# A change to a kernel

A Trainium2 kernel in Tile for eight cores. Each change is traced through the code before it is run; then its result is given, and at the end why.

## The inputs

From the reference program:

~~~python
D_MODEL = 2048
BATCH = 1
SEQ = 256
DEPTH = 1
N_META = 16
CHUNK = 64
MIX_WIDTH = D_MODEL
GLA_WIDTH = MIX_WIDTH // 2
POOL_WIDTH = MIX_WIDTH - GLA_WIDTH
GLA_HEADS = 4
GLA_DV = GLA_WIDTH // GLA_HEADS
GLA_DK = GLA_DV // 2
GLA_KW = GLA_HEADS * GLA_DK
GATE_RANK = 16
GATE_TAU = 16.0
POOL_WINDOWS = (2, 4, 8, 16)
POOL_GROUPS = len(POOL_WINDOWS)
POOL_GC = POOL_WIDTH // POOL_GROUPS
D_FF = 4 * D_MODEL
EPS = 1e-6
SPLIT_POINTS = (
    GLA_KW,
    2 * GLA_KW,
    2 * GLA_KW + GLA_WIDTH,
    2 * GLA_KW + 2 * GLA_WIDTH,
    2 * GLA_KW + 2 * GLA_WIDTH + GATE_RANK,
)
D_IN = 2 * GLA_KW + 2 * GLA_WIDTH + GATE_RANK + POOL_WIDTH
kernel_name = "hybrid_gla_multiscale_pool_meta"
_drawn_inputs = setup_float32
def setup_float32(seed: int = 0) -> dict:
    key = jax.random.key(0)
    ks = jax.random.split(key, 16)
    f32 = jnp.float32
    nrm = lambda k, shape, s: jax.random.normal(k, shape, f32) * s
    return {
        "x": nrm(ks[0], (BATCH, SEQ, D_MODEL), 1.0),
        "meta_tokens": nrm(ks[1], (N_META, D_MODEL), 1.0),
        "norm1_w": 1.0 + nrm(ks[2], (DEPTH, D_MODEL), 0.02),
        "w_in": nrm(ks[3], (DEPTH, D_MODEL, D_IN), D_MODEL ** -0.5),
        "gate_w2": nrm(ks[4], (DEPTH, GATE_RANK, GLA_KW), GATE_RANK ** -0.5),
        "gate_b": nrm(ks[5], (DEPTH, GLA_KW), 0.1),
        "gla_norm_w": 1.0 + nrm(ks[6], (DEPTH, GLA_DV), 0.02),
        "pool_w": nrm(ks[7], (DEPTH, POOL_GROUPS, POOL_GC, POOL_GC), POOL_GC ** -0.5),
        "pool_scale": 1.0 + nrm(ks[8], (DEPTH, POOL_WIDTH), 0.1),
        "w_out": nrm(ks[9], (DEPTH, MIX_WIDTH, D_MODEL), MIX_WIDTH ** -0.5),
        "norm2_w": 1.0 + nrm(ks[10], (DEPTH, D_MODEL), 0.02),
        "mlp_w1": nrm(ks[11], (DEPTH, D_MODEL, D_FF), D_MODEL ** -0.5),
        "mlp_w2": nrm(ks[12], (DEPTH, D_FF, D_MODEL), D_FF ** -0.5),
        "final_norm_w": 1.0 + nrm(ks[13], (D_MODEL,), 0.02),
    }
def setup_float32(seed=0):
    import zlib
    import numpy as np
    out = dict(_drawn_inputs(seed))
    spreads = {}
    factors = {'norm1_w': 3.012,
     'gate_b': 3.486,
     'gla_norm_w': 20.308,
     'norm2_w': 10.806,
     'final_norm_w': 21.343,
     'pool_scale': 3.202}
    for name, (base, spread) in spreads.items():
        noise = np.random.default_rng([zlib.crc32(name.encode()), seed]).standard_normal(out[name].shape)
        drawn = base * np.exp(spread * noise) if base else spread * noise
        out[name] = __import__('jax').numpy.asarray(drawn.astype(out[name].dtype))
    for name, factor in factors.items():
        out[name] = (out[name] * factor).astype(out[name].dtype)
    return out
def setup_inputs():
    return {k: jnp.asarray(v).astype(jnp.bfloat16) for k, v in setup_float32(0).items()}
~~~

## The kernel

This version passes the check below.

~~~python
import ml_dtypes
import numpy as np
from concourse import mybir, bass
F32 = mybir.dt.float32
BF = mybir.dt.bfloat16
I32 = mybir.dt.int32
ALU = mybir.AluOpType
ACTF = mybir.ActivationFunctionType
AX = mybir.AxisListType
GROUPS = [list(range(8))]
EPS = 1e-6
D = 2048
KT = 16
def input_shard_spec():
    ax = ("core_a", "core_b", "hbm")
    head = ("core_a", "core_b")
    return {
        "gate_w2": (None, None, head),
        "gate_b": (None, head),
        "gla_norm_w": (None, "hbm"),
        "pool_w": (None, head, "hbm", None),
        "pool_scale": (None, head),
        "w_out": (None, None, ax),
        "norm2_w": (None, ax),
        "mlp_w1": (None, None, ax),
        "mlp_w2": (None, ax, None),
        "final_norm_w": (ax,),
    }
def _tables():
    ident = np.eye(128, dtype=np.float32)
    causal = (np.arange(128)[:, None] <= np.arange(128)[None, :]).astype(np.float32)
    sel8 = np.zeros((128, 16), np.float32)
    for p in range(128):
        sel8[p, p // 8] = 1.0
    common = np.concatenate([ident, causal, sel8], axis=1)
    per = np.zeros((8, 128, 640), np.float32)
    for pid in range(8):
        w = (2, 4, 8, 16)[pid // 2]
        cur = np.zeros((128, 128), np.float32)
        prev = np.zeros((128, 128), np.float32)
        for t in range(128):
            for u in range(t - w + 1, t + 1):
                if u >= 0:
                    cur[u, t] += 1.0 / w
                else:
                    prev[128 + u, t] += 1.0 / w
            cur[t, t] -= 1.0
        half = pid // 4
        per[pid, :, 128 * half:128 * half + 128] = ident
        per[pid, :, 256:384] = cur
        per[pid, :, 384:512] = prev
        per[pid, 0:16, 512:640] = prev[112:128]
    return common.astype(ml_dtypes.bfloat16), per.astype(ml_dtypes.bfloat16)
def kernel(tc, ins, outs):
    nc = tc.nc
    x, meta, w_in = ins["x"], ins["meta_tokens"], ins["w_in"]
    out = outs[0]
    common_np, per_np = _tables()
    c_tab = nc.inline_tensor(common_np, name="common_table")
    p_tab = nc.inline_tensor(per_np, name="core_table")
    from contextlib import ExitStack
    with ExitStack() as es:
        W = es.enter_context(tc.sbuf_pool(name="w", bufs=1))
        psT = es.enter_context(tc.psum_pool(name="psT", bufs=4))
        psA = es.enter_context(tc.psum_pool(name="psA", bufs=4))
        def sb(shape, dt, name, tag=None):
            return W.tile(shape, dt, name=name, tag=tag or name)
        def pt(shape, dt, name):
            return psT.tile(shape, dt, name=name, tag="T")
        def pa(shape, name):
            return psA.tile(shape, F32, name=name, tag="A")
        NB = 4
        C0 = 192
        NR = [144, 128]
        COL = [0, 144]
        poolG = [sb([128, 8, 256], BF, f"poolG{b}") for b in range(2)]
        glaG = [sb([128, 8, 130], BF, f"glaG{b}") for b in range(2)]
        hG = [sb([128, 8, 258], BF, f"hG{b}") for b in range(2)]
        rG = [[sb([128, 8, 64], BF, f"rG{b}_{j}") for j in range(NB)] for b in range(2)]
        fG = [[sb([128, 8, C0], BF, f"fGa{b}"), sb([128, 8, 260 - C0], BF, f"fGb{b}")] for b in range(2)]
        pA = [sb([128, 8, NR[b]], BF, f"pA{b}") for b in range(2)]
        pB = [sb([128, 8, NR[b]], BF, f"pB{b}") for b in range(2)]
        rA = [sb([128, 8, NR[b]], BF, f"rA{b}") for b in range(2)]
        rB = [sb([128, 8, NR[b]], BF, f"rB{b}") for b in range(2)]
        shared = [t[:] for t in rA + rB + poolG + glaG + hG + rG[0] + rG[1] + fG[0] + fG[1]]
        cc = es.enter_context(tc.collective(replica_groups=GROUPS, shared_outs=shared, sems=22))
        es.enter_context(tc.manual_schedule())
        sems = list(cc.sems)
        def gather(dst, src):
            s = sems.pop()
            inc = cc.remote_dma_broadcast_einops(dst[:].bitcast(I32), src[:].bitcast(I32), remote_sem=s, repeat="R p f -> S p R f")
            cc.wait_inc(s, inc, acquire=[dst[:]])
        def a2a(dst, src):
            s = sems.pop()
            inc = cc.remote_dma_broadcast_einops(dst[:], src[:], remote_sem=s, rearrange="R p S c -> S p R c")
            cc.wait_inc(s, inc, acquire=[dst[:]])
        AHEAD = 3
        stream = []
        def paced(out_, in_):
            d = nc.sync.dma_start(out=out_, in_=in_)
            if len(stream) >= AHEAD:
                tc.add_manual_dep(d.ins, stream[-AHEAD].ins.name,
                                  mybir.DependencyInfo(mybir.DependencyClass.Sync, mybir.DependencyReason.DATA), reason="pace")
            stream.append(d)
        ctab = sb([128, 272], BF, "ctab")
        xb = [sb([128, D], BF, f"x{b}") for b in range(2)]
        xm = sb([16, D], BF, "xm")
        xm8 = sb([128, 256], BF, "xm8")
        n1r = sb([16, 128], BF, "n1r")
        wg = sb([128, KT, 16], BF, "wg")
        win = sb([128, KT, 512], BF, "win")
        gw2 = sb([16, 128], BF, "gw2")
        gbr = sb([1, 128], BF, "gbr")
        vecs = sb([5, 128], BF, "vecs")
        ptab = sb([128, 640], BF, "ptab")
        pw = sb([128, 256], BF, "pw")
        wv = w_in[0].rearrange("(k p) c -> p k c", p=128)
        nc.scalar.dma_start(out=ctab[:], in_=c_tab[:, :])
        nc.scalar.dma_start(out=n1r[:], in_=ins["norm1_w"][0, :].rearrange("(k p) -> k p", p=128))
        nc.scalar.dma_start(out=xm[:], in_=meta[:, :])
        nc.scalar.dma_start(out=xm8[:], in_=meta[:, :].rearrange("r (c f) -> (r c) f", f=256))
        nc.scalar.preload_act_table_set("natural_log_exp_and_others")
        for hf in range(2):
            nc.sync.dma_start(out=xb[0][:, hf * 1024:hf * 1024 + 1024], in_=x[0, 0:128, hf * 1024:hf * 1024 + 1024])
        pid = nc.sync.partition_id()
        col = pid * 512 + (pid + 2) // 8 * 16
        def load_win(k0, k1):
            nc.sync.dma_start(out=win[:, k0:k1, :], in_=wv[:, k0:k1, bass.ds(col, 512)])
        load_win(0, 4)
        nc.sync.dma_start(out=wg[:], in_=wv[:, :, 3072:3088])
        load_win(4, 9)
        nc.sync.dma_start(out=gw2[:], in_=ins["gate_w2"][0, :, :])
        nc.sync.dma_start(out=gbr[:], in_=ins["gate_b"][:, :])
        load_win(9, 14)
        load_win(14, 16)
        nc.sync.dma_start(out=xb[1][:], in_=x[0, 128:256, :])
        nc.sync.dma_start(out=ptab[:], in_=p_tab[bass.ds(pid, 1), :, :].rearrange("a p c -> p (a c)"))
        nc.sync.dma_start(out=pw[:], in_=ins["pool_w"][0, 0, :, :])
        nc.sync.dma_start(out=vecs[0:1, :], in_=ins["gla_norm_w"][:, :])
        nc.sync.dma_start(out=vecs[1:3, :], in_=ins["pool_scale"][0, :].rearrange("(a p) -> a p", p=128))
        nc.sync.dma_start(out=vecs[3:5, :], in_=ins["norm2_w"][0, :].rearrange("(a p) -> a p", p=128))
        wo = sb([128, 16, 256], BF, "wo")
        wov = ins["w_out"][0].rearrange("(k p) c -> p k c", p=128)
        xr = sb([128, 2, 256], BF, "xr")
        fnw = sb([128, 256], BF, "fnw")
        fnws = sb([128, 256], F32, "fnws")
        for k in (8, 12, 0, 4):
            paced(wo[:, k:k + 4], wov[:, k:k + 4])
        paced(xr[:], x[0].rearrange("(b p) c -> p b c", p=128)[:, :, bass.ds(pid * 256, 256)])
        w1 = [sb([128, KT, 256], BF, f"w1_{i}") for i in range(4)]
        w1v = ins["mlp_w1"][0].rearrange("(k p) c -> p k c", p=128)
        for i in range(4):
            for k in range(0, KT, 4):
                paced(w1[i][:, k:k + 4], w1v[:, k:k + 4, i * 256:(i + 1) * 256])
        w2 = [sb([128, 2, D], BF, f"w2_{i}") for i in range(2)]
        w2v = ins["mlp_w2"][0].rearrange("(m p) c -> p m c", p=128)
        def load_w2(i, dst):
            for m in range(2):
                for c in range(0, D, 1024):
                    paced(dst[:, m, c:c + 1024], w2v[:, 2 * i + m, c:c + 1024])
        for i in range(2):
            load_w2(i, w2[i])
        zero = sb([128, 256], BF, "zero")
        nc.gpsimd.memset(zero[:], 0.0)
        def warm(n):
            ps = pt([128, 256], F32, "warm")
            for _ in range(n):
                nc.tensor.matmul(ps[:], zero[:, 0:128], zero[:], start=True, stop=True)
        onesf = sb([128, 128], F32, "onesf")
        nc.gpsimd.memset(onesf[:], 1.0)
        onesb = sb([128, 144], BF, "onesb")
        nc.gpsimd.memset(onesb[:], 1.0)
        epsb = {}
        for n_ in (256, D):
            epsb[n_] = sb([128, 1], F32, f"eps{n_}")
            nc.gpsimd.memset(epsb[n_][:], n_ * EPS)
        sT = [sb([128, 128], BF, f"sT{b}") for b in range(2)]
        for b in range(2):
            nc.gpsimd.memset(sT[b][:], 0.0)
        ident = ctab[:, 0:128]
        identf = sb([128, 128], F32, "identf")
        causal = sb([128, 128], I32, "causal")
        sel8 = sb([128, 16], F32, "sel8")
        nc.gpsimd.tensor_copy(sel8[:], ctab[:, 256:272])
        nc.gpsimd.tensor_copy(identf[:], ident)
        nc.gpsimd.tensor_copy(causal[:], ctab[:, 128:256])
        mI = [ptab[:, 0:128], ptab[:, 128:256]]
        tcur, tprev, tprev16 = ptab[:, 256:384], ptab[:, 384:512], ptab[0:16, 512:640]
        def vec_cols(src, n, name, scale=1.0):
            ps = pt([128, 16], BF, "psvec")
            nc.tensor.transpose(ps[:, 0:n], src[0:n, :], ident[0:n, 0:n])
            t = sb([128, n], F32, name)
            nc.vector.tensor_scalar(out=t[:], in0=ps[:, 0:n], scalar1=scale, scalar2=None, op0=ALU.mult)
            return t
        xT = sb([128, KT, 272], BF, "xT")
        junk = sb([128, D], BF, "junk")
        R = sb([128, 272], F32, "R")
        dg = sb([128, 2, 128], F32, "dg")
        dgm = sb([16, 16], F32, "dgm")
        rstd = [sb([128, 1], F32, f"rstd{b}") for b in range(2)]
        rm = sb([16, 1], F32, "rm")
        def rsq(dst, src, n):
            nc.scalar.activation(dst, src, ACTF.Ln, bias=epsb[n][0:dst.shape[0], :])
            nc.scalar.activation(dst, dst, ACTF.Exp, scale=-0.5)
        def trans_x(b, half):
            ps = pt([128, 8, 128], BF, "psx")
            for k8 in range(8):
                k = half * 8 + k8
                nc.tensor.transpose(ps[:, k8, :], xb[b][:, k * 128:(k + 1) * 128], ident)
            return ps
        def evac_x(b, half, ps, act=False):
            c0 = 16 + 128 * b
            if act:
                for k8 in range(8):
                    nc.scalar.activation(xT[:, 8 * half + k8, c0:c0 + 128], ps[:, k8, :], ACTF.Copy, scale=n1[:, 8 * half + k8:8 * half + k8 + 1])
            else:
                nc.vector.tensor_tensor(out=xT[:, 8 * half:8 * half + 8, c0:c0 + 128], in0=ps[:],
                                        in1=n1[:, 8 * half:8 * half + 8].unsqueeze(2).to_broadcast([128, 8, 128]), op=ALU.mult)
        def stats(b):
            ss = sb([128, 1], F32, f"ss{b}")
            nc.scalar.activation(junk[:], xb[b][:], ACTF.Square, accum_out=ss[:])
            rsq(rstd[b][:], ss[:], D)
        def make_R(b):
            ps = pt([128, 144], F32, "psR")
            nc.vector.tensor_scalar(out=dg[:, b, :], in0=identf[:], scalar1=rstd[b][:], scalar2=None, op0=ALU.mult)
            if b == 0:
                nc.vector.tensor_scalar(out=dgm[:], in0=identf[0:16, 0:16], scalar1=rm[:], scalar2=None, op0=ALU.mult)
                nc.tensor.matmul(ps[:, 0:16], onesf[0:16, :], dgm[:], start=True, stop=True)
                nc.tensor.matmul(ps[:, 16:144], onesf[:], dg[:, 0, :], start=True, stop=True)
                nc.vector.tensor_copy(R[:, 0:144], ps[:])
            else:
                nc.tensor.matmul(ps[:, 0:128], onesf[:], dg[:, 1, :], start=True, stop=True)
                nc.vector.tensor_copy(R[:, 144:272], ps[:, 0:128])
        def proj_mm(ps, b, blk, k0, k1):
            n, c0 = NR[b], COL[b]
            for k in range(k0, k1):
                nc.tensor.matmul(ps[:], win[:, k, blk * 128:blk * 128 + 128], xT[:, k, c0:c0 + n], start=(k == 0), stop=(k == KT - 1))
        def send_proj(b, pss):
            n = NR[b]
            dA = pA[b][:].rearrange("p (i d) c -> p i d c", d=2)
            dB = pB[b][:].rearrange("p (d i) c -> p i d c", d=2)
            for dst in (dA, dB):
                for blk in range(4):
                    src = pss[blk][:].unsqueeze(1).to_broadcast([128, 2, n])
                    if blk % 2 == 0:
                        nc.scalar.copy(dst[:, blk], src)
                    else:
                        nc.vector.tensor_copy(dst[:, blk], src)
                if dst is dA:
                    a2a(rA[b], pA[b])
                else:
                    a2a(rB[b], pB[b])
        nat_m = sb([16, 256], BF, "nat_m")
        nat = [sb([128, 256], BF, f"nat{b}") for b in range(2)]
        def natural(b):
            o = NR[b] - 128
            for dst, r0, r1, rs in ([(nat_m, 0, 16, rm)] if b == 0 else []) + [(nat[b], o, o + 128, rstd[b])]:
                ps = pt([r1 - r0, 2, 128], F32, "psn")
                for vi in range(2):
                    for i in range(2):
                        nc.tensor.matmul(ps[:, vi, :], rB[b][:, 2 + 4 * vi + i, r0:r1], mI[i], start=(i == 0), stop=(i == 1))
                nc.scalar.activation(dst[:], ps[:].rearrange("p a c -> p (a c)"), ACTF.Copy, scale=rs[:])
        QS = 128.0 ** -0.5
        EQ = [sb([128, 128], F32, f"EQ{b}") for b in range(2)]
        EK = [sb([128, 128], F32, f"EK{b}") for b in range(2)]
        sc = [sb([128, 4], F32, f"sc{b}") for b in range(2)]
        Em = sb([128, 16], F32, "Em")
        gT = [sb([16, NR[b]], BF, f"gT{b}") for b in range(2)]
        def gate_proj(b):
            n = NR[b]
            psg = pt([16, 144], F32, "psg")
            for k in range(KT):
                nc.tensor.matmul(psg[:, 0:n], wg[:, k, :], xT[:, k, COL[b]:COL[b] + n], start=(k == 0), stop=(k == KT - 1))
            nc.vector.tensor_tensor(out=gT[b][:], in0=psg[:, 0:n], in1=R[0:16, COL[b]:COL[b] + n], op=ALU.mult)
        def gates(b):
            n = NR[b]
            o = n - 128
            pg = pt([128, 144], F32, "pg")
            nc.tensor.matmul(pg[:, 0:n], gw2[:], gT[b][:], start=True, stop=False)
            nc.tensor.matmul(pg[:, 0:n], gbr[:], onesb[0:1, 0:n], start=False, stop=True)
            ab = sb([128, n], F32, f"ab{b}")
            mn = sb([128, n], F32, f"mn{b}")
            nc.scalar.activation(ab[:], pg[:, 0:n], ACTF.Abs)
            nc.scalar.activation(ab[:], ab[:], ACTF.Exp, scale=-1.0)
            nc.scalar.activation(ab[:], ab[:], ACTF.Ln, bias=1.0)
            nc.vector.tensor_scalar(out=mn[:], in0=pg[:, 0:n], scalar1=0.0, scalar2=None, op0=ALU.min)
            G = sb([128, n], F32, f"G{b}")
            nc.vector.tensor_tensor_scan(out=G[:], data0=mn[:], data1=ab[:], initial=0.0, op0=ALU.add, op1=ALU.subtract)
            Gref = G[:, o + 63:o + 64]
            D_ = sb([128, 128], F32, f"D{b}")
            nc.vector.tensor_scalar(out=D_[:], in0=G[:, o:n], scalar1=Gref, scalar2=None, op0=ALU.subtract)
            E = sb([128, 2, 128], F32, f"E{b}")
            nc.scalar.activation(E[:, 1, :], D_[:], ACTF.Exp, scale=-1.0 / 16)
            nc.scalar.activation(E[:, 0, :], D_[:], ACTF.Exp, scale=1.0 / 16)
            c0 = 16 + 128 * b
            s = sc[b]
            if b == 0:
                G0 = G[:, 15:16]
                nc.vector.tensor_scalar(out=Em[:], in0=G[:, 0:16], scalar1=G0, scalar2=None, op0=ALU.subtract)
                nc.vector.tensor_tensor(out=s[:, 0:1], in0=Gref, in1=G0, op=ALU.subtract)
                nc.vector.tensor_tensor(out=s[:, 1:2], in0=G[:, n - 1:n], in1=Gref, op=ALU.subtract)
                nc.vector.tensor_tensor(out=s[:, 2:3], in0=G[:, n - 1:n], in1=G0, op=ALU.subtract)
                nc.scalar.activation(Em[:], Em[:], ACTF.Exp, scale=-1.0 / 16)
                nc.scalar.activation(s[:, 0:3], s[:, 0:3], ACTF.Exp, scale=1.0 / 16)
            else:
                nc.scalar.activation(s[:, 0:1], Gref, ACTF.Exp, scale=1.0 / 16)
            nc.vector.tensor_tensor(out=EK[b][:], in0=E[:, 1, :], in1=R[:, c0:c0 + 128], op=ALU.mult)
            nc.vector.scalar_tensor_tensor(out=EQ[b][:], in0=E[:, 0, :], scalar=QS, in1=R[:, c0:c0 + 128], op0=ALU.mult, op1=ALU.mult)
            if b == 0:
                nc.vector.tensor_tensor(out=Em[:], in0=Em[:], in1=R[:, 0:16], op=ALU.mult)
        ppay = [sb([128, 256], BF, f"ppay{b}") for b in range(2)]
        cv = [sb([128, 128], BF, f"cv{b}") for b in range(2)]
        def pool_conv(b):
            ps = pt([128, 128], F32, "psc")
            if b == 0:
                nc.tensor.matmul(ps[:], nat_m[:, 128:256], tprev16, start=True, stop=False)
            else:
                nc.tensor.matmul(ps[:], nat[0][:, 128:256], tprev, start=True, stop=False)
            nc.tensor.matmul(ps[:], nat[b][:, 128:256], tcur, start=False, stop=True)
            nc.vector.tensor_copy(cv[b][:], ps[:])
        def pool_mix(b):
            ps2 = pt([128, 2, 128], F32, "psp")
            for dh in range(2):
                nc.tensor.matmul(ps2[:, dh, :], pw[:, dh * 128:(dh + 1) * 128], cv[b][:], start=True, stop=True)
            for dh in range(2):
                nc.scalar.activation(ppay[b][:, dh * 128:(dh + 1) * 128], ps2[:, dh, :], ACTF.Copy, scale=vc[:, 1 + dh:2 + dh])
            gather(poolG[b], ppay[b])
        gpay = [sb([128, 130], BF, f"gpay{b}") for b in range(2)]
        S0 = sb([128, 128], F32, "S0")
        S1 = sb([128, 128], F32, "S1")
        ki = [sb([128, 128], BF, f"ki{b}") for b in range(2)]
        qd = [sb([128, 128], BF, f"qd{b}") for b in range(2)]
        Sb = [sb([128, 128], BF, f"Sb{b}") for b in range(2)]
        ke = sb([128, 16], BF, "ke")
        keT = sb([16, 128], BF, "keT")
        kn = sb([128, 128], BF, "kn")
        rr = [sb([128, 128], F32, f"rr{b}") for b in range(2)]
        er = [sb([128, 128], F32, f"er{b}") for b in range(2)]
        o2 = [sb([128, 128], BF, f"o2{b}") for b in range(2)]
        def gla_scores(b):
            o = NR[b] - 128
            nc.vector.tensor_tensor(out=ki[b][:], in0=rA[b][:, 1, o:o + 128], in1=EK[b][:], op=ALU.mult)
            nc.vector.tensor_tensor(out=qd[b][:], in0=rA[b][:, 0, o:o + 128], in1=EQ[b][:], op=ALU.mult)
            pss = pt([128, 128], F32, "pss")
            nc.tensor.matmul(pss[:], ki[b][:], qd[b][:], start=True, stop=True)
            nc.vector.copy_predicated(sT[b][:], causal[:], pss[:])
        def meta_keys():
            nc.vector.tensor_tensor(out=ke[:], in0=rA[0][:, 1, 0:16], in1=Em[:], op=ALU.mult)
            ps = pt([16, 128], BF, "pske")
            nc.tensor.transpose(ps[:], ke[:], ident)
            nc.vector.tensor_copy(keT[:], ps[:])
        def meta_state():
            ps0 = pt([128, 128], F32, "ps0")
            nc.tensor.matmul(ps0[:], keT[:], nat_m[:, 0:128], start=True, stop=True)
            nc.vector.tensor_scalar(out=Sb[0][:], in0=ps0[:], scalar1=sc[0][:, 0:1], scalar2=None, op0=ALU.mult)
            nc.vector.tensor_scalar(out=S0[:], in0=ps0[:], scalar1=sc[0][:, 2:3], scalar2=None, op0=ALU.mult)
        def gla_o(b):
            pso = pt([128, 128], F32, "pso")
            nc.tensor.matmul(pso[:], nat[b][:, 0:128], sT[b][:], start=True, stop=False)
            nc.tensor.matmul(pso[:], Sb[b][:], qd[b][:], start=False, stop=True)
            return pso
        def next_state():
            pskn = pt([128, 128], BF, "pskn")
            nc.tensor.transpose(pskn[:], ki[0][:], ident)
            nc.vector.tensor_copy(kn[:], pskn[:])
            psd = pt([128, 128], F32, "psd")
            nc.tensor.matmul(psd[:], kn[:], nat[0][:, 0:128], start=True, stop=True)
            nc.vector.scalar_tensor_tensor(out=S1[:], in0=psd[:], scalar=sc[0][:, 1:2], in1=S0[:], op0=ALU.mult, op1=ALU.add)
        def state_in():
            nc.vector.tensor_scalar(out=Sb[1][:], in0=S1[:], scalar1=sc[1][:, 0:1], scalar2=None, op0=ALU.mult)
        def gate_r(b):
            o = NR[b] - 128
            psr = pt([128, 128], F32, "psr")
            for i in range(2):
                nc.tensor.matmul(psr[:], mI[i], rB[b][:, 4 + i, o:o + 128], start=(i == 0), stop=(i == 1))
            c0 = 16 + 128 * b
            nc.vector.tensor_tensor(out=rr[b][:], in0=psr[:], in1=R[:, c0:c0 + 128], op=ALU.mult)
            nc.vector.tensor_scalar(out=er[b][:], in0=rr[b][:], scalar1=-80.0, scalar2=None, op0=ALU.max)
            nc.scalar.activation(er[b][:], er[b][:], ACTF.Exp, scale=-1.0)
            nc.vector.tensor_scalar(out=er[b][:], in0=er[b][:], scalar1=1.0, scalar2=None, op0=ALU.add)
            nc.vector.reciprocal(er[b][:], er[b][:])
            nc.vector.scalar_tensor_tensor(out=rr[b][:], in0=rr[b][:], scalar=glaw[:], in1=er[b][:], op0=ALU.mult, op1=ALU.mult)
        def gla_out(b, pso):
            nc.scalar.activation(o2[b][:], pso[:], ACTF.Square)
            nc.vector.tensor_tensor(out=gpay[b][:, 0:128], in0=pso[:], in1=rr[b][:], op=ALU.mult)
            pq = pt([128, 1], F32, "pq")
            nc.tensor.matmul(pq[:], o2[b][:], onesb[:, 0:1], start=True, stop=True)
            nc.vector.tensor_copy(gpay[b][:, 128:130].bitcast(F32), pq[:])
            gather(glaG[b], gpay[b])
        hres = [sb([128, 256], F32, f"hres{b}") for b in range(2)]
        hpay = [sb([128, 258], BF, f"hpay{b}") for b in range(2)]
        ysb = sb([128, 2, 4, 256], BF, "ysum")
        def wout_pool(b):
            pv = poolG[b][:].rearrange("p (g j) c -> p g j c", j=2)
            nc.vector.tensor_tensor(out=ysb[:, b], in0=pv[:, :, 0, :], in1=pv[:, :, 1, :], op=ALU.add)
            psp = pa([128, 256], "psp2")
            for i in range(8):
                g, dh = i // 2, i % 2
                nc.tensor.matmul(psp[:], ysb[:, b, g, dh * 128:(dh + 1) * 128], wo[:, 8 + i, :], start=(i == 0), stop=(i == 7))
            nc.vector.tensor_tensor(out=hres[b][:], in0=psp[:], in1=xr[:, b, :], op=ALU.add)
        def wout_gla(b):
            h = hres[b]
            ssg = glaG[b][:, :, 128:130].bitcast(F32).rearrange("p (h j) c -> p h (j c)", j=2)
            rh = sb([128, 4], F32, f"rh{b}")
            nc.vector.tensor_tensor(out=rh[:], in0=ssg[:, :, 0], in1=ssg[:, :, 1], op=ALU.add)
            rsq(rh[:], rh[:], 256)
            for hp in range(2):
                ph = pa([128, 2, 256], "ph")
                for h2 in range(2):
                    for j in range(2):
                        r = (hp * 2 + h2) * 2 + j
                        nc.tensor.matmul(ph[:, h2, :], glaG[b][:, r, 0:128], wo[:, r, :], start=(j == 0), stop=(j == 1))
                for h2 in range(2):
                    hd = hp * 2 + h2
                    nc.vector.scalar_tensor_tensor(out=h[:], in0=ph[:, h2, :], scalar=rh[:, hd:hd + 1], in1=h[:], op0=ALU.mult, op1=ALU.add)
            hb = sb([128, 256], BF, f"hb{b}")
            jk = sb([128, 256], BF, f"jk{b}")
            nc.scalar.activation(jk[:], h[:], ACTF.Square, accum_out=hpay[b][:, 256:258].bitcast(F32))
            nc.vector.tensor_copy(hb[:], h[:])
            ps = pt([128, 2, 128], BF, "pth")
            for ct in range(2):
                nc.tensor.transpose(ps[:, ct, :], hb[:, ct * 128:(ct + 1) * 128], ident)
            nc.vector.tensor_scalar(out=hpay[b][:, 0:128], in0=ps[:, 0, :], scalar1=vc[:, 3:4], scalar2=None, op0=ALU.mult)
            nc.scalar.activation(hpay[b][:, 128:256], ps[:, 1, :], ACTF.Copy, scale=vc[:, 4:5])
            gather(hG[b], hpay[b])
        aTb = sb([128, 2, 8, 128], BF, "aT")
        aT = [aTb[:, b] for b in range(2)]
        r2 = [sb([128, 1], F32, f"r2_{b}") for b in range(2)]
        def mlp1(b, mps):
            if 0 in mps:
                nc.vector.tensor_reduce(out=r2[b][:], in_=hG[b][:, :, 256:258].bitcast(F32).rearrange("p r c -> p (r c)"), axis=AX.X, op=ALU.add)
                nc.vector.tensor_scalar(out=r2[b][:], in0=r2[b][:], scalar1=1.0 / D, scalar2=EPS, op0=ALU.mult, op1=ALU.add)
                nc.vector.reciprocal(r2[b][:], r2[b][:])
            for mp in mps:
                ps = pa([128, 2, 128], "psu")
                for m2 in range(2):
                    for k in range(KT):
                        r, ct = k // 2, k % 2
                        nc.tensor.matmul(ps[:, m2, :], w1[mp][:, k, m2 * 128:(m2 + 1) * 128],
                                         hG[b][:, r, ct * 128:(ct + 1) * 128], start=(k == 0), stop=(k == KT - 1))
                up = sb([128, 2, 128], BF, f"up{b}_{mp}", tag=f"up{mp % 2}")
                nc.scalar.activation(up[:], ps[:], ACTF.Relu)
                nc.vector.tensor_tensor(out=aT[b][:, 2 * mp:2 * mp + 2, :], in0=up[:], in1=ps[:], op=ALU.mult)
        def w2r(m, j):
            return w2[m // 2][:, m % 2, :].rearrange("p (s j c) -> p s j c", s=8, j=NB)[:, :, j, :]
        def send_y(b, j, ps):
            pay = sb([128, 8, 64], BF, f"mp{b}_{j}")
            if j % 2 == 0:
                nc.scalar.activation(pay[:], ps[:], ACTF.Copy, scale=r2[b][:])
            else:
                nc.vector.tensor_scalar(out=pay[:], in0=ps[:], scalar1=r2[b][:], scalar2=None, op0=ALU.mult)
            a2a(rG[b][j], pay)
        def mlp2_stream(b):
            pss = [pa([128, 8, 64], "psm2") for _ in range(NB)]
            for m in range(8):
                for j in range(NB):
                    nc.tensor.matmul(pss[j][:], aT[b][:, m, :], w2r(m, j), start=(m == 0), stop=(m == 7))
            for j in range(NB):
                send_y(b, j, pss[j])
        def mlp2_piece(b, j):
            ps = pt([128, 8, 64], F32, "psm3")
            for m in range(8):
                nc.tensor.matmul(ps[:], aT[b][:, m, :], w2r(m, j), start=(m == 0), stop=(m == 7))
            send_y(b, j, ps)
        y = [sb([128, 256], F32, f"y{b}") for b in range(2)]
        fpay = [[sb([128, C0], BF, f"fpa{b}"), sb([128, 260 - C0], BF, f"fpb{b}")] for b in range(2)]
        psy = {}
        def sum_piece(b, j):
            if j == 0:
                psy[b] = pa([128, 256], "psy")
            for r in range(8):
                nc.tensor.matmul(psy[b][:, j * 64:(j + 1) * 64], ident, rG[b][j][:, r, :], start=(r == 0), stop=(r == 7))
        def send_f(b, part):
            c0, c1 = (0, C0) if part == 0 else (C0, 256)
            n = c1 - c0
            jk = sb([128, n], BF, f"jf{b}_{part}")
            nc.vector.tensor_tensor(out=y[b][:, c0:c1], in0=psy[b][:, c0:c1], in1=hres[b][:, c0:c1], op=ALU.add)
            nc.scalar.activation(jk[:], y[b][:, c0:c1], ACTF.Square,
                                 accum_out=fpay[b][1][:, 256 - C0 + 2 * part:256 - C0 + 2 * part + 2].bitcast(F32))
            nc.vector.tensor_tensor(out=fpay[b][part][:, 0:n], in0=y[b][:, c0:c1], in1=fnws[:, c0:c1], op=ALU.mult)
            gather(fG[b][part], fpay[b][part])
        def final(b):
            r3 = sb([128, 1], F32, f"r3_{b}")
            nc.vector.tensor_reduce(out=r3[:], in_=fG[b][1][:, :, 256 - C0:260 - C0].bitcast(F32), axis=AX.XY, op=ALU.add)
            rsq(r3[:], r3[:], D)
            ot = sb([128, 8, 256], BF, f"ot{b}", tag=f"x{b}")
            for half in range(2):
                r0, r1 = half * 4, half * 4 + 4
                nc.vector.tensor_scalar(out=ot[:, r0:r1, 0:C0], in0=fG[b][0][:, r0:r1, :], scalar1=r3[:], scalar2=None, op0=ALU.mult)
                nc.scalar.activation(ot[:, r0:r1, C0:256], fG[b][1][:, r0:r1, 0:256 - C0], ACTF.Copy, scale=r3[:])
                nc.sync.dma_start(out=out[0, b * 128:(b + 1) * 128, half * 1024:(half + 1) * 1024].rearrange("p (r c) -> p r c", c=256), in_=ot[:, r0:r1, :])
        warm(12)
        n1 = vec_cols(n1r, 16, "n1", D ** 0.5)
        t0 = trans_x(0, 0)
        stats(0)
        t1 = trans_x(0, 1)
        evac_x(0, 0, t0)
        ssm = sb([128, 1], F32, "ssm")
        nc.scalar.activation(junk[:, 0:256], xm8[:], ACTF.Square, accum_out=ssm[:])
        psm = pt([128, KT, 16], BF, "psm")
        for k in range(KT):
            nc.tensor.transpose(psm[:, k, :], xm[:, k * 128:(k + 1) * 128], ident[0:16, 0:16])
        nc.vector.tensor_tensor(out=xT[:, :, 0:16], in0=psm[:], in1=n1[:].unsqueeze(2).to_broadcast([128, KT, 16]), op=ALU.mult)
        evac_x(0, 1, t1)
        psz = pt([16, 1], F32, "psz")
        nc.tensor.matmul(psz[:], sel8[:], ssm[:], start=True, stop=True)
        rsq(rm[:], psz[:], D)
        make_R(0)
        warm(3)
        pp0 = [pa([128, 144], "pst") for _ in range(4)]
        def proj0(k0, k1):
            for k in range(k0, k1):
                for blk in range(4):
                    proj_mm(pp0[blk], 0, blk, k, k + 1)
        proj0(0, 4)
        gate_proj(0)
        proj0(4, 9)
        gates(0)
        proj0(9, 16)
        send_proj(0, pp0)
        t0 = trans_x(1, 0)
        t1 = trans_x(1, 1)
        stats(1)
        evac_x(1, 0, t0)
        gla_scores(0)
        meta_keys()
        vc = vec_cols(vecs, 5, "vc")
        glaw = sb([128, 1], F32, "glaw")
        nc.vector.tensor_scalar(out=glaw[:], in0=vc[:, 0:1], scalar1=16.0, scalar2=None, op0=ALU.mult)
        evac_x(1, 1, t1)
        natural(0)
        meta_state()
        pp1 = []
        for blk in range(4):
            pp1.append(pa([128, 128], "pst"))
        proj_mm(pp1[0], 1, 0, 0, KT)
        pool_conv(0)
        gate_r(0)
        pso0 = gla_o(0)
        pool_mix(0)
        gla_out(0, pso0)
        proj_mm(pp1[1], 1, 1, 0, KT)
        make_R(1)
        next_state()
        proj_mm(pp1[2], 1, 2, 0, KT)
        gate_proj(1)
        gates(1)
        proj_mm(pp1[3], 1, 3, 0, KT)
        send_proj(1, pp1)
        w2b = sb([128, 4, D], BF, "w2b", tag="win")
        for i in range(2):
            w2.append(w2b[:, 2 * i:2 * i + 2])
            load_w2(2 + i, w2[2 + i])
        paced(fnw[:], ins["final_norm_w"][:].partition_broadcast(128))
        state_in()
        wout_pool(0)
        wout_gla(0)
        gla_scores(1)
        natural(1)
        pool_conv(1)
        gate_r(1)
        pso1 = gla_o(1)
        pool_mix(1)
        gla_out(1, pso1)
        wout_pool(1)
        wout_gla(1)
        mlp1(0, [0, 1, 2, 3])
        mlp1(1, [0, 1, 2, 3])
        nc.vector.tensor_scalar(out=fnws[:], in0=fnw[:], scalar1=D ** 0.5, scalar2=None, op0=ALU.mult)
        mlp2_stream(0)
        mlp2_piece(1, 0)
        for j in range(4):
            sum_piece(0, j)
        send_f(0, 0)
        send_f(0, 1)
        mlp2_piece(1, 1)
        mlp2_piece(1, 2)
        sum_piece(1, 0)
        final(0)
        mlp2_piece(1, 3)
        sum_piece(1, 1)
        sum_piece(1, 2)
        send_f(1, 0)
        sum_piece(1, 3)
        send_f(1, 1)
        final(1)
~~~

## The check

Each version is built for the chip and then run in the instruction-level simulator with its race detector on. The run must end, and the outputs must be finite and agree with the reference within bounds. A version can fail by a data race, a semaphore race, a deadlock, NaN or inf, wrong values, a read of memory that it has not written, or a refusal by the build. The simulator fills memory that was never written with NaN and refuses most reads of bytes that still belong to an earlier tile. Tile gives a tile its slot at its first write; tiles of one tag take their slots in the order in which the code first writes them, while other ready work may be reordered; a deadlock over slots is found when the kernel is built.

## Change 1, to the kernel above

~~~diff
--- before.py
+++ after.py
@@ -96,8 +96,12 @@
             cc.wait_inc(s, inc, acquire=[dst[:]])
         AHEAD = 3
         stream = []
+        hold = []
         def paced(out_, in_):
             d = nc.sync.dma_start(out=out_, in_=in_)
+            if hold:
+                tc.add_manual_dep(d.ins, hold.pop().ins.name,
+                                  mybir.DependencyInfo(mybir.DependencyClass.Sync, mybir.DependencyReason.DATA), reason="exchange first")
             if len(stream) >= AHEAD:
                 tc.add_manual_dep(d.ins, stream[-AHEAD].ins.name,
                                   mybir.DependencyInfo(mybir.DependencyClass.Sync, mybir.DependencyReason.DATA), reason="pace")
@@ -127,8 +131,8 @@
         def load_win(k0, k1):
             nc.sync.dma_start(out=win[:, k0:k1, :], in_=wv[:, k0:k1, bass.ds(col, 512)])
         load_win(0, 4)
+        load_win(4, 9)
         nc.sync.dma_start(out=wg[:], in_=wv[:, :, 3072:3088])
-        load_win(4, 9)
         nc.sync.dma_start(out=gw2[:], in_=ins["gate_w2"][0, :, :])
         nc.sync.dma_start(out=gbr[:], in_=ins["gate_b"][:, :])
         load_win(9, 14)
@@ -144,24 +148,25 @@
         xr = sb([128, 2, 256], BF, "xr")
         fnw = sb([128, 256], BF, "fnw")
         fnws = sb([128, 256], F32, "fnws")
-        for k in (8, 12, 0, 4):
-            paced(wo[:, k:k + 4], wov[:, k:k + 4])
-        paced(xr[:], x[0].rearrange("(b p) c -> p b c", p=128)[:, :, bass.ds(pid * 256, 256)])
         w1 = [sb([128, KT, 256], BF, f"w1_{i}") for i in range(4)]
         w1v = ins["mlp_w1"][0].rearrange("(k p) c -> p k c", p=128)
-        for i in range(4):
-            for k in range(0, KT, 4):
-                paced(w1[i][:, k:k + 4], w1v[:, k:k + 4, i * 256:(i + 1) * 256])
         w2 = [sb([128, 2, D], BF, f"w2_{i}") for i in range(2)]
         w2v = ins["mlp_w2"][0].rearrange("(m p) c -> p m c", p=128)
         def load_w2(i, dst):
             for m in range(2):
                 for c in range(0, D, 1024):
                     paced(dst[:, m, c:c + 1024], w2v[:, 2 * i + m, c:c + 1024])
-        for i in range(2):
-            load_w2(i, w2[i])
+        def load_weights():
+            paced(xr[:], x[0].rearrange("(b p) c -> p b c", p=128)[:, :, bass.ds(pid * 256, 256)])
+            for k in (8, 12, 0, 4):
+                paced(wo[:, k:k + 4], wov[:, k:k + 4])
+            for i in range(4):
+                for k in range(0, KT, 4):
+                    paced(w1[i][:, k:k + 4], w1v[:, k:k + 4, i * 256:(i + 1) * 256])
+            for i in range(2):
+                load_w2(i, w2[i])
         zero = sb([128, 256], BF, "zero")
-        nc.gpsimd.memset(zero[:], 0.0)
+        nc.vector.memset(zero[:], 0.0)
         def warm(n):
             ps = pt([128, 256], F32, "warm")
             for _ in range(n):
@@ -208,9 +213,13 @@
                 k = half * 8 + k8
                 nc.tensor.transpose(ps[:, k8, :], xb[b][:, k * 128:(k + 1) * 128], ident)
             return ps
-        def evac_x(b, half, ps, act=False):
+        def evac_x(b, half, ps, act=False, q=None):
             c0 = 16 + 128 * b
-            if act:
+            if q is not None:
+                k0 = 8 * half + 4 * q
+                nc.vector.tensor_tensor(out=xT[:, k0:k0 + 4, c0:c0 + 128], in0=ps[:, 4 * q:4 * q + 4],
+                                        in1=n1[:, k0:k0 + 4].unsqueeze(2).to_broadcast([128, 4, 128]), op=ALU.mult)
+            elif act:
                 for k8 in range(8):
                     nc.scalar.activation(xT[:, 8 * half + k8, c0:c0 + 128], ps[:, k8, :], ACTF.Copy, scale=n1[:, 8 * half + k8:8 * half + k8 + 1])
             else:
@@ -245,11 +254,12 @@
                     if blk % 2 == 0:
                         nc.scalar.copy(dst[:, blk], src)
                     else:
-                        nc.vector.tensor_copy(dst[:, blk], src)
+                        last = nc.vector.tensor_copy(dst[:, blk], src)
                 if dst is dA:
                     a2a(rA[b], pA[b])
                 else:
                     a2a(rB[b], pB[b])
+            return last
         nat_m = sb([16, 256], BF, "nat_m")
         nat = [sb([128, 256], BF, f"nat{b}") for b in range(2)]
         def natural(b):
@@ -259,7 +269,10 @@
                 for vi in range(2):
                     for i in range(2):
                         nc.tensor.matmul(ps[:, vi, :], rB[b][:, 2 + 4 * vi + i, r0:r1], mI[i], start=(i == 0), stop=(i == 1))
-                nc.scalar.activation(dst[:], ps[:].rearrange("p a c -> p (a c)"), ACTF.Copy, scale=rs[:])
+                if dst is nat_m:
+                    nc.vector.tensor_scalar(out=dst[:], in0=ps[:].rearrange("p a c -> p (a c)"), scalar1=rs[:], scalar2=None, op0=ALU.mult)
+                else:
+                    nc.scalar.activation(dst[:], ps[:].rearrange("p a c -> p (a c)"), ACTF.Copy, scale=rs[:])
         QS = 128.0 ** -0.5
         EQ = [sb([128, 128], F32, f"EQ{b}") for b in range(2)]
         EK = [sb([128, 128], F32, f"EK{b}") for b in range(2)]
@@ -375,10 +388,11 @@
                 nc.tensor.matmul(psr[:], mI[i], rB[b][:, 4 + i, o:o + 128], start=(i == 0), stop=(i == 1))
             c0 = 16 + 128 * b
             nc.vector.tensor_tensor(out=rr[b][:], in0=psr[:], in1=R[:, c0:c0 + 128], op=ALU.mult)
-            nc.vector.tensor_scalar(out=er[b][:], in0=rr[b][:], scalar1=-80.0, scalar2=None, op0=ALU.max)
+            nc.scalar.activation(er[b][:], rr[b][:], ACTF.Abs)
             nc.scalar.activation(er[b][:], er[b][:], ACTF.Exp, scale=-1.0)
-            nc.vector.tensor_scalar(out=er[b][:], in0=er[b][:], scalar1=1.0, scalar2=None, op0=ALU.add)
-            nc.vector.reciprocal(er[b][:], er[b][:])
+            nc.scalar.activation(er[b][:], er[b][:], ACTF.Ln, bias=1.0)
+            nc.vector.scalar_tensor_tensor(out=er[b][:], in0=rr[b][:], scalar=0.0, in1=er[b][:], op0=ALU.min, op1=ALU.subtract)
+            nc.scalar.activation(er[b][:], er[b][:], ACTF.Exp)
             nc.vector.scalar_tensor_tensor(out=rr[b][:], in0=rr[b][:], scalar=glaw[:], in1=er[b][:], op0=ALU.mult, op1=ALU.mult)
         def gla_out(b, pso):
             nc.scalar.activation(o2[b][:], pso[:], ACTF.Square)
@@ -404,6 +418,8 @@
             rh = sb([128, 4], F32, f"rh{b}")
             nc.vector.tensor_tensor(out=rh[:], in0=ssg[:, :, 0], in1=ssg[:, :, 1], op=ALU.add)
             rsq(rh[:], rh[:], 256)
+            hb = sb([128, 256], BF, f"hb{b}")
+            jk = sb([128, 256], BF, f"jk{b}")
             for hp in range(2):
                 ph = pa([128, 2, 256], "ph")
                 for h2 in range(2):
@@ -412,17 +428,15 @@
                         nc.tensor.matmul(ph[:, h2, :], glaG[b][:, r, 0:128], wo[:, r, :], start=(j == 0), stop=(j == 1))
                 for h2 in range(2):
                     hd = hp * 2 + h2
-                    nc.vector.scalar_tensor_tensor(out=h[:], in0=ph[:, h2, :], scalar=rh[:, hd:hd + 1], in1=h[:], op0=ALU.mult, op1=ALU.add)
-            hb = sb([128, 256], BF, f"hb{b}")
-            jk = sb([128, 256], BF, f"jk{b}")
-            nc.scalar.activation(jk[:], h[:], ACTF.Square, accum_out=hpay[b][:, 256:258].bitcast(F32))
-            nc.vector.tensor_copy(hb[:], h[:])
+                    nc.vector.scalar_tensor_tensor(out=h[:] if hd < 3 else hb[:], in0=ph[:, h2, :], scalar=rh[:, hd:hd + 1], in1=h[:], op0=ALU.mult, op1=ALU.add)
+            nc.scalar.activation(jk[:], hb[:], ACTF.Square, accum_out=hpay[b][:, 256:258].bitcast(F32))
             ps = pt([128, 2, 128], BF, "pth")
             for ct in range(2):
                 nc.tensor.transpose(ps[:, ct, :], hb[:, ct * 128:(ct + 1) * 128], ident)
             nc.vector.tensor_scalar(out=hpay[b][:, 0:128], in0=ps[:, 0, :], scalar1=vc[:, 3:4], scalar2=None, op0=ALU.mult)
             nc.scalar.activation(hpay[b][:, 128:256], ps[:, 1, :], ACTF.Copy, scale=vc[:, 4:5])
             gather(hG[b], hpay[b])
+            nc.vector.scalar_tensor_tensor(out=h[:], in0=ph[:, 1, :], scalar=rh[:, 3:4], in1=h[:], op0=ALU.mult, op1=ALU.add)
         aTb = sb([128, 2, 8, 128], BF, "aT")
         aT = [aTb[:, b] for b in range(2)]
         r2 = [sb([128, 1], F32, f"r2_{b}") for b in range(2)]
@@ -489,72 +503,75 @@
                 nc.vector.tensor_scalar(out=ot[:, r0:r1, 0:C0], in0=fG[b][0][:, r0:r1, :], scalar1=r3[:], scalar2=None, op0=ALU.mult)
                 nc.scalar.activation(ot[:, r0:r1, C0:256], fG[b][1][:, r0:r1, 0:256 - C0], ACTF.Copy, scale=r3[:])
                 nc.sync.dma_start(out=out[0, b * 128:(b + 1) * 128, half * 1024:(half + 1) * 1024].rearrange("p (r c) -> p r c", c=256), in_=ot[:, r0:r1, :])
-        warm(12)
+        warm(13)
+        t0 = trans_x(0, 0)
         n1 = vec_cols(n1r, 16, "n1", D ** 0.5)
-        t0 = trans_x(0, 0)
-        stats(0)
         t1 = trans_x(0, 1)
         evac_x(0, 0, t0)
-        ssm = sb([128, 1], F32, "ssm")
-        nc.scalar.activation(junk[:, 0:256], xm8[:], ACTF.Square, accum_out=ssm[:])
+        evac_x(0, 1, t1, act=True)
         psm = pt([128, KT, 16], BF, "psm")
         for k in range(KT):
             nc.tensor.transpose(psm[:, k, :], xm[:, k * 128:(k + 1) * 128], ident[0:16, 0:16])
         nc.vector.tensor_tensor(out=xT[:, :, 0:16], in0=psm[:], in1=n1[:].unsqueeze(2).to_broadcast([128, KT, 16]), op=ALU.mult)
-        evac_x(0, 1, t1)
-        psz = pt([16, 1], F32, "psz")
-        nc.tensor.matmul(psz[:], sel8[:], ssm[:], start=True, stop=True)
-        rsq(rm[:], psz[:], D)
-        make_R(0)
-        warm(3)
+        warm(4)
+        ssm = sb([128, 1], F32, "ssm")
+        nc.scalar.activation(junk[:, 0:256], xm8[:], ACTF.Square, accum_out=ssm[:])
         pp0 = [pa([128, 144], "pst") for _ in range(4)]
         def proj0(k0, k1):
             for k in range(k0, k1):
                 for blk in range(4):
                     proj_mm(pp0[blk], 0, blk, k, k + 1)
+        psz = pt([16, 1], F32, "psz")
+        nc.tensor.matmul(psz[:], sel8[:], ssm[:], start=True, stop=True)
         proj0(0, 4)
+        rsq(rm[:], psz[:], D)
+        stats(0)
+        proj0(4, 9)
+        make_R(0)
         gate_proj(0)
-        proj0(4, 9)
+        proj0(9, 11)
         gates(0)
-        proj0(9, 16)
-        send_proj(0, pp0)
+        proj0(11, 16)
+        hold.append(send_proj(0, pp0))
+        load_weights()
         t0 = trans_x(1, 0)
         t1 = trans_x(1, 1)
-        stats(1)
-        evac_x(1, 0, t0)
-        gla_scores(0)
-        meta_keys()
+        evac_x(1, 1, t1, act=True)
+        evac_x(1, 0, t0, q=0)
         vc = vec_cols(vecs, 5, "vc")
         glaw = sb([128, 1], F32, "glaw")
         nc.vector.tensor_scalar(out=glaw[:], in0=vc[:, 0:1], scalar1=16.0, scalar2=None, op0=ALU.mult)
-        evac_x(1, 1, t1)
+        gla_scores(0)
+        meta_keys()
+        pp1 = [pa([128, 128], "pst") for blk in range(4)]
+        evac_x(1, 0, t0, q=1)
         natural(0)
+        psr0 = gate_r(0)
         meta_state()
-        pp1 = []
-        for blk in range(4):
-            pp1.append(pa([128, 128], "pst"))
-        proj_mm(pp1[0], 1, 0, 0, KT)
+        proj_mm(pp1[0], 1, 0, 0, 8)
+        pso0 = gla_o(0)
         pool_conv(0)
-        gate_r(0)
-        pso0 = gla_o(0)
+        proj_mm(pp1[0], 1, 0, 8, 12)
         pool_mix(0)
         gla_out(0, pso0)
+        proj_mm(pp1[0], 1, 0, 12, 16)
+        stats(1)
         proj_mm(pp1[1], 1, 1, 0, KT)
-        make_R(1)
         next_state()
         proj_mm(pp1[2], 1, 2, 0, KT)
+        make_R(1)
+        wout_pool(0)
+        proj_mm(pp1[3], 1, 3, 0, KT)
+        wout_gla(0)
+        send_proj(1, pp1)
         gate_proj(1)
         gates(1)
-        proj_mm(pp1[3], 1, 3, 0, KT)
-        send_proj(1, pp1)
         w2b = sb([128, 4, D], BF, "w2b", tag="win")
         for i in range(2):
             w2.append(w2b[:, 2 * i:2 * i + 2])
             load_w2(2 + i, w2[2 + i])
         paced(fnw[:], ins["final_norm_w"][:].partition_broadcast(128))
         state_in()
-        wout_pool(0)
-        wout_gla(0)
         gla_scores(1)
         natural(1)
         pool_conv(1)
@@ -562,9 +579,11 @@
         pso1 = gla_o(1)
         pool_mix(1)
         gla_out(1, pso1)
+        mlp1(0, [0])
         wout_pool(1)
+        mlp1(0, [1])
         wout_gla(1)
-        mlp1(0, [0, 1, 2, 3])
+        mlp1(0, [2, 3])
         mlp1(1, [0, 1, 2, 3])
         nc.vector.tensor_scalar(out=fnws[:], in0=fnw[:], scalar1=D ** 0.5, scalar2=None, op0=ALU.mult)
         mlp2_stream(0)
~~~

### Trace

1. The hunks in order.
 - `hold` and `paced`: one Sync edge from a held instruction to the first paced DMA.
 - `wg` and `load_win(4, 9)` swap on the SP queue.
 - `load_weights()` defers the `xr`, `wo`, `w1` and `w2` loads.
 - `zero` is memset on VectorE.
 - `evac_x` gains `q`, four k rows each.
 - `send_proj` returns its last vector copy.
 - `natural` evacuates `nat_m` on VectorE.
 - `gate_r` builds the sigmoid from Abs, Exp, Ln, min, Exp.
 - `wout_gla` writes the fourth head sum into `hb` (BF) and updates `h` after the gather.
 - Main sequence: start-up, `stats`, `make_R`, `gates`, `gate_r(0)` and `gla_o(0)` move. `wout_pool(0)` now precedes `proj_mm(pp1[3])`, and `wout_gla(0)` precedes `send_proj(1)`. Both use PSUM tag "A".
 - `mlp1(0, ...)` is split around `wout_pool(1)` and `wout_gla(1)`.

2. Does `hold.pop()` see a valid instruction? `last` is set for blk 1 and 3 of dA, then dB, so it ends as the dB copy of blk 3. The list holds one entry, so the first `paced` (`xr`) takes it and later calls find it empty. The copy depends on `pp0[3]`, which needs `win` and `xT`, and those loads are issued before `load_weights`. No cycle arises.

3. Are the deferred loads in place before use? `xr` and `wo` are written under those names by `load_weights()`, traced before `wout_pool(0)`. `w1` and `w2` come before `mlp1` and `mlp2_stream`. `w2b` takes tag "win" after all four blocks of `proj_mm(..., 1, ...)`, with reads traced earlier. The swap of `wg` leaves it before `gate_proj(0)`.

4. Does `evac_x` cover xT? For b=1, half 1 goes on ScalarE, k=8..15, columns 144:272. Half 0 goes as q=0 (k 0..3, ps 0:4) and q=1 (k 4..7, ps 4:8). For b=0, half 0 is whole on VectorE and half 1 on ScalarE, columns 16:144, and `xT[:, :, 0:16]` comes from `psm`. All 16 rows are written before the first `proj_mm` of each block, and `n1` is traced before every use.

5. Start-up statistics: `ssm` is written, `psz` multiplies it, and `rsq(rm)` and `stats(0)` follow. `make_R(0)` then reads `rm` and `rstd[0]`, and `gate_proj(0)` reads R after that. `stats(1)` precedes `make_R(1)`, which precedes `gate_proj(1)`. These orders hold.

6. Is the new sigmoid right? exp(min(r,0) − ln(1+exp(−|r|))) is 1/(1+e^−r) for either sign of r. For r = −100, exp(−100) is about 0, ln 1 = 0, and the result is exp(−100), finite. `psr0` receives None and is never used. `glaw` is written before `gate_r(0)`. The Trainium skill page on activation tables puts exp and ln together in one set; Abs was already used beside them.

7. Is the head sum preserved? With hp=1, h2=1, hd=3, `hb` takes ph·rh + h while h still holds three heads. The trailing line uses `ph[:, 1, :]`, the last `ph`, with `rh[:, 3:4]`, so h gains the fourth head exactly once. The Square reads a rounded `hb`, a relative change near 2^-9 per element. `nat_m` uses `rm` [16,1] on a 16-partition PSUM source, which is legal for VectorE.

8. Semaphores: rA and rB take 4, poolG 2, glaG 2, hG 2, rG 8, fG 4, total 22. Each pop is a distinct semaphore, and the changed call order is the same on every core.

9. Tag "T", four slots: `t0` is held until q=1 while `t1`, `psvec`, `pss`, `pske` pass. `t1` is read at once, so at most `t0`, one or two transients and the next tile are live. Later `pso0` is held across `psc`, `psp` (one tile with two halves) and `pq`. Each frees by lines traced before the next need.

10. Tag "A", four slots. `pp0[0..3]` are released by the copies of `send_proj(0)`. First writes then go: `pp1[0]` slot 1, `pp1[1]` slot 2, `pp1[2]` slot 3, `psp2` in `wout_pool(0)` slot 4. `psp2` is read last by the add into `hres[0]`, traced before `proj_mm(pp1[3], 1, 3, 0, KT)`, so `pp1[3]` takes slot 4. Now all four slots hold pp1 tiles.

11. Can `ph` of `wout_gla(0)` get a slot? Its first matmul is `nc.tensor.matmul(ph[:, h2, :], glaG[b][:, r, 0:128], ...)`. No pp1 tile may be released until its readers in `send_proj(1, pp1)` have run: `nc.scalar.copy(dst[:, blk], src)` and `last = nc.vector.tensor_copy(dst[:, blk], src)`. Those lines are traced after `wout_gla(0)`. On VectorE, the `scalar_tensor_tensor` reading `ph` stands ahead of the blk 1 and 3 copies. On ScalarE, the Square of `hb` stands ahead of the blk 0 and 2 copies. In traced order each queue is blocked behind `ph`, and `ph` waits for those queues. The skill states VectorE and ScalarE are strict FIFO, so the chip cannot pass the head.

12. Can the builder lift the copies? They depend only on pp1, so they are ready work and a reordering scheduler could put them first and free the slots. The kernel enters `tc.manual_schedule()`, and the hand-cut pieces such as `proj_mm(pp1[0], 1, 0, 8, 12)` suggest the traced order is the issue order. What that context does is not printed. In the earlier version `send_proj(1)` stood ahead of `wout_pool(0)` and `wout_gla(0)`, so no tag "A" slot there depended on a later line.

13. The `mlp1` split: `psu` tiles are each consumed before the next pair, with `psp2` and `ph` one or two at a time. `w1` and `hG[0]` are traced earlier. No slot problem arises there.

14. Weighing: values, first writes, semaphores and tag "T" close. What remains is the fifth live tile of tag "A" in `wout_gla(0)`, whose slot can be freed only by later-traced copies. If the manual schedule keeps traced order, the cycle is certain and is found at build; if ready copies may move up, it dissolves and the kernel should be correct. The forecast leans to a slot deadlock.

Verdict before the run: it deadlocks (chance of passing: 42 in 100).

### Result

The version deadlocked.

~~~text
concourse.bass_interp.DeadlockException: Deadlock detected!
Tile ph_681 (needed by I-682, InstMatmult from kernel.py::428) is waiting for a slot of tag 'A' of pool 'psA' (bufs=4); all of that tag's slots are held by pst_534, pst_535, pst_536, pst_537.
If the tiles on a line above must be live at the same time, raise bufs= for their tag or give some of them another tag.
Core 0, ins I-683, InstMatmult from kernel.py::428 deadlocked waiting for instruction I-682, InstMatmult from kernel.py::428 to start in instruction I-683
Core 0, ins I-684, InstMatmult from kernel.py::428 deadlocked waiting for instruction I-683, InstMatmult from kernel.py::428 to start in instruction I-684
Core 0, ins I-686, InstTensorScalarPtr from kernel.py::431 deadlocked waiting for instruction I-683, InstMatmult from kernel.py::428 to complete in instruction I-686
Core 0, ins I-686, InstTensorScalarPtr from kernel.py::431 deadlocked waiting for instruction I-685, InstMatmult from kernel.py::428 to complete in instruction I-686
Core 0, ins I-687, InstTensorScalarPtr from kernel.py::431 deadlocked waiting for instruction I-686, InstTensorScalarPtr from kernel.py::431 to complete in instruction I-687
Core 0, ins I-689, InstMatmult from kernel.py::428 deadlocked waiting for instruction I-682, InstMatmul
~~~

## Trying a fix

Step 11 found it: `ph_681` is `ph` of `wout_gla(0)`, awaited by I-682, and `pst_534` to `pst_537` are the four `pp1` tiles filling `bufs=4`. Running `wout_gla(0)` before `proj_mm(pp1[3], ...)` frees one slot and keeps it ahead of `send_proj(1, pp1)`.

~~~diff
--- before.py
+++ after.py
@@ -562,6 +562,6 @@
         make_R(1)
         wout_pool(0)
+        wout_gla(0)
         proj_mm(pp1[3], 1, 3, 0, KT)
-        wout_gla(0)
         send_proj(1, pp1)
         gate_proj(1)
~~~

With three `pp1` tiles live, `psp2`, both `ph` tiles and then `pp1[3]` pass through the fourth slot in turn. Each is released by a line traced before the next first write, the last by the late update of `h`. `pth` uses tag "T", whose earlier tiles are consumed by then. Nothing in `wout_gla(0)` needs `send_proj(1, pp1)`. The remaining risk is a later fault that the build deadlock hid, such as one in the deferred loads. Chance of passing: 88 in 100.

The patched version passed the check.

The pass confirms that one tag "A" slot suffices for `psp2`, both `ph` tiles and `pp1[3]` in turn, and no hidden fault showed; the patched version was not run on a chip. The patch cures the fault. It gives up `proj_mm(pp1[3], 1, 3, 0, KT)` as work ahead of the wait for `glaG[0]`. Putting `send_proj(1, pp1)` before `wout_gla(0)` is another place to mend, untested.

## Why change 1 failed

The rule is that a tile waiting for a slot needs a release that does not itself stand behind that tile. It follows from `bufs=4` of `psA` and the traced order under `tc.manual_schedule()`; the run shows that the ready copies of `send_proj(1, pp1)` were not moved up here. Before the change, `send_proj(1, pp1)` stood ahead of both output stages, so the lines that release the `pp1` tiles stood ahead of the first writes of `psp2` and `ph`.

On a chip. The build stops while the instructions are being ordered, so no program exists and nothing reaches a chip.

The trace in hindsight. The forecast before the first run was right. Steps 10 and 11 decided it and hold. The result settles step 12's doubt, which rested on the unprinted behaviour of `tc.manual_schedule()`: the copies were not lifted. The patched version's pass bears out step 14, that only the slot of tag "A" remained. The chance of 42 gave that doubt much weight.

To carry over. When a change moves a stage that takes slots of a tag ahead of the lines that free earlier tiles of that tag, count the live tiles at each first write in traced order under a manual schedule, including one that reuses a slot just freed.
